# A change to a kernel

A Trainium2 kernel in raw Bass. Each change is traced through the code before it is run; then its result is given, and at the end why.

## The inputs

From the reference program:

~~~python
D_MODEL = 1024
BATCH = 1
SEQ = 256
DEPTH = 2
N_BRANCH = 5
BRANCH_W = D_MODEL // 4
HG_HEADS = 4
HG_DK = BRANCH_W // HG_HEADS
HG_CHUNK = 64
CONF_K = 31
SC_K = 3
AT_HEADS = 4
AT_KV_HEADS = 2
AT_HD = BRANCH_W // AT_HEADS
AT_BLOCK = 128
AT_WINDOW = 128
REL_BUCKETS = 32
REL_MAX_DIST = 128
MEM_LEN = 256
MEM_HEADS = 4
MEM_HD = BRANCH_W // MEM_HEADS
EPS = 1e-6
IN_COLS = (
    BRANCH_W, BRANCH_W, BRANCH_W, BRANCH_W, BRANCH_W,
    BRANCH_W, BRANCH_W, BRANCH_W,
    BRANCH_W, BRANCH_W, BRANCH_W, BRANCH_W,
    BRANCH_W, AT_KV_HEADS * AT_HD, AT_KV_HEADS * AT_HD, BRANCH_W,
    BRANCH_W, BRANCH_W,
)
IN_WIDTH = sum(IN_COLS)
F32 = jnp.float32
HEAD_DIM = 64
ROPE_THETA = 10000.0
Q_BLOCK = 128
LN_EPS = 1e-5
NSA_HEADS = 8
NSA_KV_HEADS = 2
NSA_GROUP = NSA_HEADS // NSA_KV_HEADS
CMP_BLOCK = 32
CMP_STRIDE = 16
CMP_HIDDEN = 2 * HEAD_DIM
SLC_BLOCK = 64
SLC_TOPN = 16
WINDOW = 512
FORCE_BONUS = 1.0e4
MOBA_HEADS = 8
MOBA_BLOCK = 256
MOBA_TOPK = 3
SB_HEADS = 16
def setup_inputs(seed=0):
    out = dict(first_inputs(seed))
    for name, value in second_inputs(seed + 1).items():
        if name != "x":
            out[name + "_2"] = value
    return out
def setup_inputs(seed=0):
    import zlib
    import numpy as np
    out = dict(_drawn_inputs(seed))
    spreads = {}
    factors = {'conf_ln_b': 4.198,
     'attn_sink': 50.099,
     'mem_norm': 4.721,
     'nsa_cmp_pos_k_2': 64.0,
     'nsa_cmp_pos_v_2': 42.163,
     'moe_b_grp_2': 21.747,
     'moe_b_rt_2': 25.899,
     'hg_lb_logits': 2.794,
     'conf_dw_b': 4.245,
     'conf_ln_g': 3.189,
     'hg_onorm': 2.695,
     'rel_bias': 3.022}
    for name, (base, spread) in spreads.items():
        noise = np.random.default_rng([zlib.crc32(name.encode()), seed]).standard_normal(out[name].shape)
        drawn = base * np.exp(spread * noise) if base else spread * noise
        out[name] = jnp.asarray(drawn.astype(out[name].dtype))
    for name, factor in factors.items():
        out[name] = (out[name] * factor).astype(out[name].dtype)
    return out
~~~

## The kernel

This version passes the check below. Parts that the changes do not touch are left out, as marked.

~~~python
import math
from contextlib import ExitStack
import numpy as np
import concourse.bass as bass
from concourse import mybir
F32 = mybir.dt.float32
F32R = mybir.dt.float32r
I32 = mybir.dt.int32
U32 = mybir.dt.uint32
ALU = mybir.AluOpType
ACT = mybir.ActivationFunctionType
AX_X = mybir.AxisListType.X
P = 128
# ... lines 14 to 18 left out
CW = 256
GSLOTS = 8
# ... lines 21 to 23 left out
    half = n_buckets // 2
# ... lines 25 to 37 left out
def nth(seen, signal):
    seen[signal.name] = seen.get(signal.name, 0) + 1
    return seen[signal.name]
def build(nc, io, out_dram, stop=None):
    x_d, mem_d = io["x"], io["mem"]
    DEPTH, D = io["norm_pre"].shape
    S = x_d.shape[1]
    M = mem_d.shape[1]
    W = io["conf_ln_g"].shape[1]
    CONF_K, SC_K = io["conf_dw_w"].shape[1], io["sc_w"].shape[1]
    NBR = io["w_gate"].shape[1]
    AT_HEADS = io["attn_sink"].shape[1]
    REL_BUCKETS = io["rel_bias"].shape[0]
    T, KT, CT = S // P, D // P, W // P
    HD, HID_ = 64, io["moe_w_gate_2"].shape[3]
    HEADS = W // HD
    NCH = D // CW
    assert S == M == 256 and D == 1024 and W == CW == 256 and DEPTH == 2
    ALPHA = float((2 * DEPTH) ** 0.25)
    flat2 = lambda a: a.rearrange("p c n -> p (c n)")
    ctx = ExitStack()
    with ctx:
        sb = lambda name, shape, dt=F32: ctx.enter_context(nc.sbuf_tensor(name, shape, dt))
        sem = lambda name: ctx.enter_context(nc.semaphore(name))
        X = sb("X", [P, T, D])
        hH, hL = (sb(name, [P, KT, S], F32R) for name in ("hH", "hL"))
        SLOTS = 3 * P
# ... lines 65 to 73 left out
        memT, MT = beneath(("memT", [P, KT, M]), ("MT", [P, KT, S]))
        gL, selR, _ = sb("gL", [P, KT, SLOTS], F32R), sb("selR", [P, T, SLOTS], F32R), sb("pad_m", [P, S])
# ... lines 76 to 78 left out
        gH, selT, _ = sb("gH", [P, KT, SLOTS], F32R), sb("selT", [P, 3, S], F32R), sb("pad_b", [P, S])
        YT, = beneath(("YT", [P, NBR, CT, S]))
        yR, _ = sb("yR", [P, 2, D], F32R), sb("pad_y", [P, 512])
# ... lines 82 to 86 left out
        MV = sb("MV", [P, T, W])
# ... lines 88 to 93 left out
        ident, mean64 = early[:, 0:P], early[:, P:2 * P]
# ... lines 95 to 110 left out
        SC = work[:, 1024:3072].rearrange("p (h q n) -> p h q n", h=HEADS, q=4)
# ... lines 112 to 129 left out
        banks = [ctx.enter_context(nc.psum_tensor(f"bank{i}", [P, 512], F32)) for i in range(8)]
# ... lines 131 to 194 left out
        hid = [flat2(L[:, 0]), flat2(L[:, 1])]
        wb_slots = [work[:, 0:2048], pflat[:, 0:2048]]
        made = {}
        filled = [sem(f"bank{i}_filled") for i in range(8)]
        emptied = [sem(f"bank{i}_emptied") for i in range(8)]
        landed = [sem(f"chunk{i}_landed") for i in range(RING + 2)]
        x_loaded = [sem(f"x{t}_loaded") for t in range(T)]
        ident_loaded, m_loaded, early_loaded, rel_loaded, small_loaded, gain_loaded, bias_loaded, sink_loaded, out_stored = map(
            sem, ("ident_loaded", "m_loaded", "early_loaded", "rel_loaded", "small_loaded", "gain_loaded", "bias_loaded", "sink_loaded", "out_stored"))
        consts_made, rstd_ready, normed, tanh_ready, fe_ready, lnf_ready = map(
# ... lines 205 to 212 stand in the diff
        late_loaded, roped, trig_arg, trig_done, gelu_arg, gelu_tanh, gelu_done = map(
            sem, ("late_loaded", "roped", "trig_arg", "trig_done", "gelu_arg", "gelu_tanh", "gelu_done"))
        gelu_bias, ln_rstd, cl_max, cl_exp, cl_ready, w_ready, sp_ln, sp_ready = map(
            sem, ("gelu_bias", "ln_rstd", "cl_max", "cl_exp", "cl_ready", "w_ready", "sp_ln",
                  "sp_ready"))
        rt_arg, rt_exp, rt_arg2, rt_exp2, combine_ready, g_tanh, h_ready = map(
            sem, ("rt_arg", "rt_exp", "rt_arg2", "rt_exp2", "combine_ready", "g_tanh", "h_ready"))
        split_ready, high_ready, rw_split, x_half, half_normed, com_split = map(
            sem, ("split_ready", "high_ready", "rw_split", "x_half", "half_normed", "com_split"))
        mask_made, summed, summed_high, mem_scaled = map(sem, ("mask_made", "summed", "summed_high", "mem_scaled"))
        branch_loaded = [sem(f"branch{i}_loaded") for i in range(2)]
        ve_done, se_done, pool_done = map(sem, ("ve_done", "se_done", "pool_done"))
        uses = [0] * 8
        idle_banks = list(range(8))
        items = {}
        def open_bank(pe, key):
            b = idle_banks.pop(0)
            if uses[b]:
                pe.wait_ge(emptied[b], uses[b])
            uses[b] += 1
            items[key] = (b, uses[b])
            return banks[b]
        def fills(key):
            idle_banks.append(items[key][0])
            splits_by[key] = len(splits)
            return filled[items[key][0]], 1
        def filled_at(key):
            return filled[items[key][0]], items[key][1]
        def empties(key):
            return emptied[items[key][0]], 1
        def emptied_at(key):
            return emptied[items[key][0]], items[key][1]
        def own(signal):
            made[signal.name] = made.get(signal.name, 0) + 1
            return made[signal.name]
        chunks = []
        splits = []
# ... lines 250 to 253 left out
        splits_by = {}
        ends = {}
# ... lines 256 to 288 left out
        def next_split(pe, parts, last_item, width=CW, spare=(False, False), scalar=False, alone=False):
            n = len(splits)
            splits.append(len(chunks))
            new_chunk(parts, last_item, n, width, spare[0])
            slot = GATE_HIGH if alone else oldest(high_order, range(HIGHS + 1 if spare[1] else HIGHS))
            high_slot.append(slot)
            high_prev.append(high_user[slot])
            cast_by_scalar.append(scalar)
            high_user[slot] = last_item
            pe.wait_ge(split_ready, n + 1)
            return high_tile(n), low_tile(splits[n])
        def rows8(w, c0, n, at=0):
            return (at, n, w[:, c0:c0 + n].rearrange("(k p) n -> p k n", p=P))
        PROWS, n_plain = {}, 0
        for l in range(DEPTH):
            for name, n in (("npre", KT // CT), ("nmem", KT // CT), ("dw", CONF_K), ("dwb", 1), ("lng", 1), ("lnb", 1),
# ... lines 305 to 313 left out
        AKV = 13
        BR_HG, BR_CF, BR_SC, BR_AT, BR_MEM = range(5)
        ORDER = (BR_SC, BR_HG, BR_MEM, BR_AT, BR_CF)
        PRE = ("cb", "ca", "cz")
        FILL = (("sc", "sv"), ("sb",), ("sz", "mq"), ("mk",), ("mv", "mz"), ("aq",), ("ak",), ("az",),
                ("hz",))
# ... lines 320 to 326 stand in the diff
        MEAN_AT, VAR_AT, CONF_AT = 7, 10, 12
        TAP_PLAN = [1] * (len(LEVELS) - 1) + [2] * ASTEPS
        TAP_PLAN += [-(-(len(TAPS) - sum(TAP_PLAN)) // MEAN_AT)] * MEAN_AT
# ... lines 330 to 341 left out
        down_done, pads_made, part_done, x_part, half_squared, mean_made = map(
            sem, ("down_done", "pads_made", "part_done", "x_part", "half_squared", "mean_made"))
        HALF = D // 2
        first_weighed, go_ready, ids_ready, mask_ready, sel_ready, xh_ready, xl_ready, sums_turned, early_probs, act_high, s_tanh, hs_high, y_high, first_done, scattered = map(
            sem, ("first_weighed", "go_ready", "ids_ready", "mask_ready", "sel_ready", "xh_ready", "xl_ready", "sums_turned", "early_probs", "act_high", "s_tanh", "hs_high",
# ... lines 347 to 362 left out
        def _(eng):
# ... lines 364 to 379 left out
            def turned_tile(tag, t):
                for half in range(2):
# ... lines 382 to 384 left out
                    for k in range(KT // 2):
                        kk = half * KT // 2 + k
                        last = nc.tensor.transpose(ps[:, k * P:(k + 1) * P], X[:, t, kk * P:(kk + 1) * P], ident)
                    last.then_inc(*fills((tag, t, half)))
            def standing_highs(dst, t, part, tiles_, first):
                w_h, w_l = tiles_
# ... lines 391 to 414 left out
            def columns(key, parts, token_major=False, width=CW, arrivals=None, spare=(False, False), scalar=False, mid=None):
                w_h, w_l = (a.rearrange("p (k n) -> p k n", k=KT) for a in next_split(eng, parts, key, width, spare, scalar))
                ps = open_bank(eng, key)
                if arrivals:
                    highs_first(ps[:, 0:S], lambda k: w_h[:, k, 0:P], lambda k: w_l[:, k, 0:P], arrivals)
                for m in range(1 if arrivals else 0, 2):
                    for k in range(KT):
                        if token_major:
                            terms = [(h[:, k, m * P:(m + 1) * P], w[:, k, 0:width])
                                     for h, w in ((hH, w_h), (hH, w_l), (hL, w_h))]
                        else:
                            terms = [(w[:, k, m * P:(m + 1) * P], h[:, k, :])
                                     for w, h in ((w_h, hH), (w_h, hL), (w_l, hH))]
                        for i, (a, b) in enumerate(terms):
                            last = mm(ps[:, m * CW:m * CW + (width if token_major else S)], a, b,
                                      start=k == 0 and i == 0, stop=k == KT - 1 and i == 2)
# ... lines 431 to 437 stand in the diff
                    rows = w[part * HALF:(part + 1) * HALF, c0 + c * 512:c0 + (c + 1) * 512]
                    tiles_[part] = [a.rearrange("p (k n) -> p k n", k=KT // 2) for a in next_split(
                        eng, [(0, None, rows.rearrange("(k p) n -> p k n", p=P))], ends_at,
                        spare=(False, near_end is not None and part == 1), scalar=2 * c + part in scalar)]
                    wide_split[name, l, c, part] = len(splits) - 1
                def products(part, t):
                    key = (name, l, c, t)
                    w_h, w_l = tiles_[part]
                    if part == 0:
                        ps[t] = open_bank(eng, key)
                    for k in range(KT // 2):
# ... lines 449 to 454 stand in the diff
                            last = mm(ps[t][:, :], a[:, kk, t * P:(t + 1) * P], b[:, k, :], start=kk == 0 and i == 0,
                                      stop=kk == KT - 1 and i == 2)
                    closed(part, t, last)
                def closed(part, t, last):
                    if part:
                        last.then_inc(*fills((name, l, c, t)))
                    elif t == T - 1:
                        last.then_inc(part_done, 1)
                        ends[name, l, c, "part"] = part_done, own(part_done)
                def arriving(part, t):
                    if part == 0:
                        turned_tile(tag, t)
                        ps[t] = open_bank(eng, (name, l, c, t))
                        for _ in range(1 + t):
# ... lines 469 to 504 left out
            for j in range(CT):
                last = nc.tensor.transpose(ps[:, j * P:j * P + n_rows], PR[0:n_rows, j * P:(j + 1) * P],
                                           ident[0:n_rows, 0:n_rows])
            last.then_inc(*fills("params"))
            for l in range(DEPTH):
                transposes(("hT", l), XN, half_normed, normed)
                def project(key, arrivals=None):
                    w_in, w_kv, c0 = io["w_in"][l], io["w_mem_kv"][l], AKV * W
                    if key == "mk":
                        eng.wait_ge(mem_scaled, (l + 1) * KT)
                        memory_columns((key, l), [rows8(w_kv, 0, W)], False)
                    elif key == "mv":
                        memory_columns((key, l), [rows8(w_kv, W, W)], True)
                    else:
                        columns((key, l), [rows8(w_in, c0 if key == "ak" else COL[key] * W, W)], key == "hi", arrivals=arrivals, scalar=key in LEVEL_CAST)
                    if key in LEVEL_CAST:
                        level_split[key, l] = len(splits) - 1
# ... lines 522 to 530 stand in the diff
                    both = [open_bank(eng, ("lev", l, i, par)) for par in range(2)]
                    for hh in range(2):
                        for q in range(2):
# ... lines 534 to 565 left out
                def att_transpose(i):
                    eng.wait_ge(probs_ready, nth(pe, probs_ready))
# ... lines 568 to 598 left out
                if l == 0:
                    eng.wait_ge(m_normed, nth(pe, m_normed))
# ... lines 601 to 641 left out
                for n in ORDER:
# ... lines 643 to 646 left out
                    b = l * NBR + g // NCH
                    eng.wait_ge(branch_loaded[b % 2], 16 * (b // 2 + 1))
                    wb = wb_slots[b % 2].rearrange("p (k n) -> p k n", k=CT)
# ... lines 650 to 660 stand in the diff
                        if g == MEAN_AT:
                            eng.wait_ge(conv_ready, nth(pe, conv_ready))
                            key = ("cmean", l)
                            ps = open_bank(eng, key)
                            for j in range(CT):
                                last = mm(ps[:, 0:S], meanW[:, :], convc[:, j * S:(j + 1) * S], start=j == 0, stop=j == CT - 1)
                            last.then_inc(*fills(key))
                        if g == VAR_AT:
                            eng.wait_ge(cf_sq, nth(pe, cf_sq))
                            key = ("cvar", l)
                            ps = open_bank(eng, key)
                            for j in range(CT):
                                last = mm(ps[:, 0:S], meanW[:, :], QL[0][:, j * S:(j + 1) * S], start=j == 0,
# ... lines 674 to 681 stand in the diff
            w_ab = io["ab_w_in_2"][0]
            HW_ = 2 * HD
            o_kc, o_vc, o_ks, o_vs, o_kw, o_vw = (NSA_H * HD + KV * HD * i for i in range(6))
# ... lines 685 to 694 left out
            for done in (x_half, x_part, x_ready):
                eng.wait_ge(done, nth(pe, done))
            transposes(("xT", 0), X, x_half, x_ready, x_part)
# ... lines 698 to 836 left out
            def moe(l):
# ... lines 838 to 962 left out
                def front(i, first=None, second=None, between=()):
# ... lines 964 to 979 left out
                    for c in range(2):
                        parts = [(HID * a, HID, (name, l, who, half * c, half * (c + 1)))
                                 for a, name in enumerate(("moe_w_gate_2", "moe_w_up_2"))]
                        w_h, w_l = (a.rearrange("p (k n) -> p k n", k=half) for a in next_split(
# ... lines 984 to 987 left out
                        for k in range(half):
                            kk = half * c + k
# ... lines 990 to 1009 left out
                def down(i, between=None):
                    if not dense(i):
                        q = "ABC".index(SEQ[i][0])
                        closes = i == last_of[q]
                        w_h, w_l = down_weights(i, ("y", l, q, 1) if closes else ("down", l, i))
# ... lines 1015 to 1031 left out
                    w_h, w_l = down_weights(i, ("acc", l, T - 1, 1) if ends_all else ("down", l, i))
# ... lines 1033 to 1154 left out
        def _(sp):
# ... lines 1156 to 1166 left out
            for i, (parts, _, _, _) in enumerate(chunks):
                if raw_prev[i] is not None:
                    sp.wait_ge(*done_at(raw_prev[i]))
                for at, n, src in parts:
                    if isinstance(src, tuple):
                        src = expert_rows(*src)
                    dst = raw_tile(i).rearrange("p (k n) -> p k n", k=src.shape[1])
                    if n is not None:
                        dst = dst[:, :, at:at + n]
                    sp.dma_start(dst, src).then_inc(landed[raw_slot[i]], 16)
# ... lines 1177 to 1179 left out
            sp.dma_start(out_dram[0, P:S, 0:HALF], X[:, 1, 0:HALF]).then_inc(out_stored, 16)
            sp.wait_ge(x_ready, n_x)
            sp.dma_start(out_dram[0, P:S, HALF:], X[:, 1, HALF:]).then_inc(out_stored, 16)
            sp.wait_ge(out_stored, 48)
        @block.gpsimd
        def _(eng):
# ... lines 1186 to 1206 left out
            eng.dma_start(rel_d.ap().rearrange("h p n -> p h n"), relwide).then_inc(rel_stored, 16)
            eng.wait_ge(rel_stored, 16)
# ... lines 1209 to 1211 left out
            for l in range(DEPTH):
# ... lines 1213 to 1215 left out
                for b, n in enumerate(ORDER):
                    if b < 2:
                        eng.wait_ge(*filled_at(("ho", l)))
                    else:
                        eng.wait_ge(*filled_at(("br", l, NCH * (b - 1) - 1)))
                    slot = (l * NBR + b) % 2
                    eng.dma_start(wb_slots[slot].rearrange("p (k n) -> p k n", k=CT),
# ... lines 1223 to 1229 stand in the diff
            eng.wait_ge(x_ready, nth(po, x_ready))
            eng.wait_ge(x_ready, nth(po, x_ready))
            eng.dma_start(late_c, io["const_late"]).then_inc(late_loaded, 16)
# ... lines 1233 to 1245 left out
            for i in range(2 * DEPTH):
                if i == 0:
                    eng.wait_ge(*emptied_at(("out", DEPTH - 1, 1, T - 1)))
                else:
# ... lines 1250 to 1261 left out
                    eng.wait_ge(x_ready, nth(po, x_ready))
# ... lines 1263 to 1267 left out
        def _(eng):
            ac = {}
# ... lines 1270 to 1272 left out
            eng.dma_start(ident, io["const_early"][:, 0:P]).then_inc(ident_loaded, 16)
            eng.dma_start(PR[0:n_rows, :], io["param_rows"]).then_inc(small_loaded, 16)
            def rms_stats(src, dst, n, signal, at=0, arrives=lambda t: None):
                q, ln, r = (small[:, at + 2 * i:at + 2 * i + 2] for i in range(3))
                for t in range(T):
                    one = slice(t, t + 1)
                    arrives(t)
                    act(dst[:, t, :], src[:, t, :], ACT.Square, accum_out=q[:, one]).then_inc(se_done, 1)
# ... lines 1281 to 1285 left out
            def copy_out(key, dst, width=512, scale=1.0, part=P):
                eng.wait_ge(*filled_at(key))
                ps = banks[items[key][0]]
                act(dst, ps[0:part, 0:width], ACT.Copy, scale=scale).then_inc(*empties(key))
            def tanh_out(key, dst, then):
                eng.wait_ge(*filled_at(key))
                ps = banks[items[key][0]]
                act(dst, ps[:, :], ACT.Tanh, scale=0.5).then_inc(then, 1)
                eng.wait_ge(then, own(then))
            def gained(tag, name, l):
                for i in range(KT // 2):
                    eng.wait_ge(*filled_at((tag, i)))
                    ps = banks[items[(tag, i)][0]]
                    for k in range(2):
                        kk = 2 * i + k
# ... lines 1301 to 1308 left out
            for l in range(DEPTH):
# ... lines 1310 to 1343 left out
                def projected(key):
# ... lines 1345 to 1353 left out
                    elif key == "ak":
# ... lines 1355 to 1359 left out
                        act(VT[0], ps[:, S:2 * S], ACT.Copy).then_inc(*empties(("ak", l)))
                    elif key not in ("ca", "sv"):
                        dst = dict(sc=sct, sb=sbb, mq=mq, mk=mk, mv=flat3(MV[:, :, :]), aq=aq)[key]
                        copy_out((key, l), dst, scale=HD ** -0.5 if key in ("mq", "aq") else 1.0)
                def level_high(key):
                    n = level_split[key, l]
                    eng.wait_ge(*landed_at(splits[n]))
                    eng.wait_ge(*done_at(high_prev[n]))
                    act(high_tile(n), raw_tile(splits[n]), ACT.Copy).then_inc(act_high, 1)
# ... lines 1369 to 1371 left out
                def gate(g):
                    n = l * len(GATE_SEQ) + g
                    if n >= GSLOTS:
                        m = n - GSLOTS
                        eng.wait_ge(*emptied_at(("br", m // len(GATE_SEQ), m % len(GATE_SEQ))))
                    if n == 0:
                        eng.wait_ge(rel_stored, 16)
                    eng.wait_ge(*filled_at(("gate", l, g)))
                    ps = banks[items[("gate", l, g)][0]]
                    act(gates[:, n % GSLOTS, :], ps[:, :], ACT.Tanh, scale=0.5).then_inc(*empties(("gate", l, g)))
                for i in range(len(LEVELS)):
                    if LEVELS[i]:
                        eng.wait_ge(level_diff, nth(ac, level_diff))
# ... lines 1385 to 1407 left out
                act(KL[1], ps[:, :], ACT.Copy).then_inc(se_done, 1)
# ... lines 1409 to 1414 left out
                for i in range(ASTEPS):
                    if i < 2 * HEADS:
                        eng.wait_ge(max_ready, nth(ac, max_ready))
                        src = flat2(L[:, i % 2])
# ... lines 1419 to 1428 left out
                            ins = act(esink[:, 0:T], negm[:, 0:T], ACT.Exp, bias=sinkb[:, k:k + 1])
                        if i < HEADS:
                            ins.then_inc(*empties(("qk", l, i)))
# ... lines 1432 to 1439 stand in the diff
                        ps = banks[items[("hms", l)][0]]
                        act(KL[0], ps[:, :], ACT.Ln, bias=cst[:, 0:1]).then_inc(*empties(("hms", l)))
                        eng.wait_ge(*emptied_at(("hms", l)))
# ... lines 1443 to 1446 left out
                def gate_high(g):
                    if g >= len(GATE_SEQ):
                        return
                    n = gate_split[l, g]
                    eng.wait_ge(*landed_at(splits[n]))
# ... lines 1452 to 1466 stand in the diff
                act(QL[0][:, 0:S], ps[:, 0:S], ACT.Ln, bias=cst[:, 0:1]).then_inc(*empties(("cvar", l)))
                eng.wait_ge(*emptied_at(("cvar", l)))
                act(QL[0][:, 0:S], QL[0][:, 0:S], ACT.Exp, scale=-0.5).then_inc(cf_rstd, 1)
                eng.wait_ge(cf_rstd, own(cf_rstd))
                eng.wait_ge(cf_n, nth(ac, cf_n))
# ... lines 1472 to 1489 stand in the diff
                squares = stat[:, 0:2 * T].rearrange("p (t c) -> p t c", t=T)
                scrap = flat2(PT[:, 0])
                for c in range(2):
                    for t in range(T):
                        key, one = ("out", l, c, t), slice(t, t + 1)
# ... lines 1495 to 1501 left out
                        act(small[:, 2 + t:3 + t], squares[:, t, 1:2], ACT.Ln, scale=1.0 / D,
# ... lines 1503 to 1510 left out
            def ln_rsqrt(t):
                if t == 0:
                    load_table(LN_EXP)
                eng.wait_ge(mean_made, nth(ac, mean_made))
# ... lines 1515 to 1517 left out
                act(stat[:, 8 + t:9 + t], stat[:, 6 + t:7 + t], ACT.Ln, scale=1.0 / D, bias=cst[:, 2:3]).then_inc(se_done, 1)
# ... lines 1519 to 1521 left out
            def plain(tag):
                for i in range(KT // 2):
                    eng.wait_ge(*filled_at((tag, i)))
                    ps = banks[items[(tag, i)][0]]
                    act(flat2(hH[:, 2 * i:2 * i + 2, :]), ps[:, :], ACT.Copy).then_inc(high_ready, 1)
                    eng.wait_ge(high_ready, own(high_ready))
            def plain_tile(tag, t):
                for half in range(2):
                    eng.wait_ge(*filled_at((tag, t, half)))
                    ps = banks[items[(tag, t, half)][0]]
                    act(hH[:, half * KT // 2:(half + 1) * KT // 2, t * P:(t + 1) * P], ps[:, :].rearrange("p (k n) -> p k n", n=P),
                        ACT.Copy).then_inc(high_ready, 1)
                    eng.wait_ge(high_ready, own(high_ready))
            def mix_high(l, c, part):
                n = wide_split["mix", l, c, part]
                eng.wait_ge(*landed_at(splits[n]))
                if high_prev[n] is not None:
                    eng.wait_ge(*done_at(high_prev[n]))
                act(high_tile(n), raw_tile(splits[n]), ACT.Copy).then_inc(act_high, 1)
                eng.wait_ge(act_high, own(act_high))
            eng.wait_ge(x_ready, nth(ac, x_ready))
            plain(("xT", 0))
            eng.wait_ge(pads_made, nth(ac, pads_made))
            eng.wait_ge(*filled_at(("rope", 0)))
            ps = banks[items[("rope", 0)][0]]
            act(raw[0][:, 0:S], ps[:, 0:S], ACT.Copy).then_inc(se_done, 1)
# ... lines 1548 to 1553 left out
            eng.wait_ge(trig_arg, nth(ac, trig_arg))
# ... lines 1555 to 1559 left out
            def compressed(c):
                eng.wait_ge(*filled_at(("cmp", c)))
                ps = banks[items[("cmp", c)][0]]
                act(cmpb[:, c:c + 1], ps[:, KV * NC_:KV * NC_ + 1], ACT.Copy).then_inc(gelu_bias, 1)
                eng.wait_ge(gelu_bias, own(gelu_bias))
                eng.wait_ge(gelu_arg, nth(ac, gelu_arg))
# ... lines 1566 to 1770 left out
        def _(eng):
# ... lines 1772 to 1774 left out
            def split_for(key, ahead=1):
                split_upto(min(len(splits), (splits_by[key] if key else 0) + ahead))
            def split_upto(upto):
                for n in range(done_splits[0], upto):
                    _, _, _, width = chunks[splits[n]]
# ... lines 1780 to 1803 left out
            def low_tile_parts(tag, t):
                for half in range(2):
                    eng.wait_ge(high_ready, nth(ve, high_ready))
                    ks, cols = slice(half * KT // 2, (half + 1) * KT // 2), slice(t * P, (t + 1) * P)
# ... lines 1808 to 1832 left out
            flat = lambda a: a.rearrange("p c n -> p (c n)")
# ... lines 1834 to 1869 left out
            for l in range(DEPTH):
# ... lines 1871 to 1952 left out
                def level_prepare(i):
# ... lines 1954 to 1963 left out
                    for d_, a_, c_ in ((0, af, af), (1, ab, bx)):
                        mid = blk(a_)[:, :, h - 1:h].to_broadcast([P, nb, 2 * h])
# ... lines 1966 to 1983 left out
                def level_scores(i):
                    h = LEVELS[i]
                    eng.wait_ge(early_loaded, 16)
                    for par in range(2):
# ... lines 1988 to 1991 left out
                        dst = SC[:, 2 * par:2 * par + 2]
# ... lines 1993 to 2024 left out
                def softmax_back(i):
# ... lines 2026 to 2036 left out
                    ins.then_inc(probs_ready, 1)
                    eng.wait_ge(probs_ready, own(probs_ready))
# ... lines 2039 to 2090 left out
                def conformer_end():
                    split_for(("cvar", l))
                    eng.wait_ge(cf_rstd, nth(ve, cf_rstd))
                    tt(cc, cc, QL[0][:, 0:S].unsqueeze(1).to_broadcast([P, CT, S]), ALU.mult).then_inc(ve_done, 1)
                    eng.wait_ge(ve_done, own(ve_done))
                    for j in range(CT):
# ... lines 2097 to 2100 left out
                    split_for(("gate", l, len(GATE_SEQ) - 2), 2)
                    eng.wait_ge(cf_e, nth(ve, cf_e))
                    stt(QL[0], QL[0], 1.0, convc, ALU.add, ALU.mult).then_inc(ve_done, 1)
                    eng.wait_ge(ve_done, own(ve_done))
                    y = flat(YT[:, BR_CF])
# ... lines 2106 to 2117 stand in the diff
                        conformer_centre()
                    if g == CONF_AT:
                        conformer_end()
                    split_for(("gate", l, g))
                    eng.wait_ge(*emptied_at(("gate", l, g)))
                    split_for(("br", l, g))
# ... lines 2124 to 2130 stand in the diff
                    eng.wait_ge(*emptied_at(("br", l, g)))
                    if not first:
# ... lines 2133 to 2143 stand in the diff
                    cols = slice(c * 512, (c + 1) * 512)
                    for t in range(T):
                        key = ("out", l, c, t)
                        split_for(key, 2 if (c, t) == (0, 1) else 1)
                        eng.wait_ge(half_squared, nth(ve, half_squared))
                        if c == 0:
                            ts(stat[:, 12 + t:13 + t], squares[:, t, 0:1], 1.0 / D, EPS, ALU.mult, ALU.add).then_inc(ve_done, 1)
                            eng.wait_ge(ve_done, own(ve_done))
                        stt(XN[:, t, cols], banks[items[key][0]][:, :], 0.5, gain[:, 0, cols], ALU.mult, ALU.mult).then_inc(*empties(key))
# ... lines 2153 to 2156 left out
                        for d0, d1, done in ((0, D, x_half),) if t == 0 else ((0, HALF, x_part), (HALF, D, x_ready)):
# ... lines 2158 to 2161 left out
            def layer_norm(sources, n, tag=None, next_split_=None):
                eng.wait_ge(gain_loaded, 16 * (DEPTH + 2 * (n + 1)))
                sums = stat[:, 0:2 * T].rearrange("p (t c) -> p t c", t=T)
                def residual(key, t, c, ahead):
                    cols = slice(c * 512, (c + 1) * 512)
# ... lines 2167 to 2207 left out
            v.tensor_copy(maskR[:, 0, :], ident).then_inc(ve_done, 1)
# ... lines 2209 to 2266 left out
            for i, dst in enumerate(dsts):
# ... lines 2268 to 2282 left out
                else:
                    for h in range(KV):
                        for a in range(2):
                            d = a if i == 0 else 0
                            rows = slice(h * HD, (h + 1) * HD)
# ... lines 2288 to 2311 left out
            def soft_back(i):
                two = stat[:, 8 * (i % 4):8 * (i % 4) + 16].rearrange("p (b n) -> p b n", b=2)
# ... lines 2314 to 2317 left out
                for b in range(2):
                    kind, h = SOFT[i + b]
                    late = att[(i + b) % 4].rearrange("p (t n) -> p t n", t=T)[:, 1, :]
# ... lines 2321 to 2379 left out
            def moe(l):
# ... lines 2381 to 2395 left out
                wide = lambda a, n: a.unsqueeze(2).to_broadcast([P, T, n])
# ... lines 2397 to 2609 left out
def shape_constants(HD, T, S, N_BUCKETS, CMP_BLOCK, CMP_STRIDE, N_EXP):
# ... lines 2611 to 2622 left out
        for at, e in enumerate(experts + [0, 1]):
            table[e, b, at] = 1.0
        table[:, b, N_EXP:N_EXP + len(experts)] = experts
    late = [turn, p >= c, later[:, 0], later[:, 1, P:], table]
# ... lines 2627 to 2634 left out
    flat = lambda parts: np.concatenate([np.asarray(a, np.float32).reshape(P, -1) for a in parts], 1)
# ... lines 2636 to 2642 left out
def packed(inputs):
    arrays = {name: np.ascontiguousarray(inputs[name]) for name in _INS}
    D, W = arrays["x"].shape[2], arrays["conf_ln_g"].shape[1]
    rows = []
# ... lines 2647 to 2660 left out
    HD, S, n_exp = arrays["hg_onorm"].shape[1], arrays["x"].shape[1], arrays["moe_w_gate_2"].shape[1]
# ... lines 2662 to 2664 left out
def kernel(**inputs):
# ... lines 2666 to 2668 left out
    arrays, io = {}, {}
    for name, a in packed(inputs).items():
        arrays[f"in_{name}"] = a
        io[name] = nc.dram_tensor(f"in_{name}", a.shape, mybir.dt.from_np(a.dtype), kind="ExternalInput").ap()
# ... lines 2673 to 2676 left out
~~~

## The check

Each version is built for the chip and then run in the instruction-level simulator with its race detector on. The run must end, and the outputs must be finite and agree with the reference within bounds. A version can fail by a data race, a semaphore race, a deadlock, NaN or inf, wrong values, a read of memory that it has not written, or a refusal by the build. The simulator fills memory that was never written with NaN and refuses most reads of bytes that still belong to an earlier tile. The race detector takes semaphore waits and drains, with what follows from them, as order. Queue order serves between TensorE's matmuls and transposes, except in the row-tile case below; on another engine it does not order a compute instruction's write after an earlier compute instruction's read, whatever the distance. It also counts as data races, when nothing orders them, two engines on one PSUM bank and 32-partition quadrant, reads included; two matmuls from different row tiles of one tiling mode into one bank and quadrant; and two Pool instructions in which different Q7 cores both read or both write the same 16 partitions, the cores being counted from each operand's start partition. A wait on an engine's compute instruction covers its earlier compute instructions. Most reads of SBUF or PSUM bytes last written under another tensor's name are refused, padding included.

## Change 1, to the kernel above

~~~diff
--- before.py
+++ after.py
@@ -205,8 +205,8 @@
             sem, ("consts_made", "rstd_ready", "normed", "tanh_ready", "fe_ready", "lnf_ready"))
         level_diff, level_exp, level_ops, h_rstd, y_ready, conv_ready = map(
             sem, ("level_diff", "level_exp", "level_ops", "h_rstd", "y_ready", "conv_ready"))
-        x_ready, merged, max_ready, soft_exp, probs_ready, rel_stored, m_rstd, m_normed = map(
-            sem, ("x_ready", "merged", "max_ready", "soft_exp", "probs_ready", "rel_stored", "m_rstd",
+        x_ready, max_ready, soft_exp, probs_ready, rel_stored, m_rstd, m_normed = map(
+            sem, ("x_ready", "max_ready", "soft_exp", "probs_ready", "rel_stored", "m_rstd",
                   "m_normed"))
         cf_sq, cf_rstd, cf_n, cf_e, lb_exp, lb_in = map(
             sem, ("cf_sq", "cf_rstd", "cf_n", "cf_e", "lb_exp", "lb_in"))
@@ -320,7 +320,7 @@
         LEVEL_CAST = ("sc", "sv", "sb", "sz", "mq", "mz", "aq", "ak", "az", "hz")
         COL = dict(hq=0, hf=1, hb=2, hi=3, hz=4, ca=5, cb=6, cz=7, sb=8, sc=9, sv=10, sz=11, aq=12, az=14, mq=15,
                    mz=16)
-        GATE_SEQ = [(n, j) for n in ORDER for j in range(NCH)]
+        GATE_SEQ = [(n, c, t) for n in ORDER for c in range(2) for t in range(T)]
         LEVELS = [128, 64, 32, 16, 8, 4, 2, 1, 0]
         ASTEPS = 2 * HEADS + 2
         TAPS = [(j, k) for j in range(CT) for k in range(CONF_K)]
@@ -431,7 +431,7 @@
                     if m == 0 and mid is not None:
                         mid()
                 last.then_inc(*fills(key))
-            def wide(name, l, c, w, c0=0, arrivals=None, mid=None, scalar=(), near_end=None, tag=None):
+            def wide(name, l, c, w, c0=0, arrivals=None, mid=None, scalar=(), near_end=None, tag=None, late=None):
                 ps, tiles_ = {}, {}
                 def part_of(part):
                     ends_at = (name, l, c, T - 1) if part else (name, l, c, "part")
@@ -449,6 +449,10 @@
                         kk = part * KT // 2 + k
                         if arrivals and t == 0 and kk * len(arrivals) % KT == 0:
                             eng.wait_ge(*arrivals[kk * len(arrivals) // KT])
+                        if late is not None and k == 0:
+                            eng.wait_ge(*emptied_at(("mg", l, part * T + t)))
+                        if late is not None and part == 0 and t == T - 1 and k % 2 == 0:
+                            late(T + k // 2)
                         if near_end is not None and (part, t, k) == (1, T - 1, KT // 2 - 1):
                             near_end()
                         for i, (a, b) in enumerate(((hH, w_h), (hH, w_l), (hL, w_h))):
@@ -522,9 +526,35 @@
                     if key == "az":
                         turn_values(("ak", l), ("av", l), VT[0])
                 def gate(g):
-                    n, j = GATE_SEQ[g]
-                    columns(("gate", l, g), [rows8(io["w_gate"][l, n], j * CW, CW)], scalar=g >= GSLOTS + 2)
+                    n, c, part = GATE_SEQ[g]
+                    keys = [("gate", l, g - part + t) for t in range(T)]
+                    ends_at = keys[-1] if part else ("gate half", l, g)
+                    rows = io["w_gate"][l, n][part * HALF:(part + 1) * HALF, c * 512:(c + 1) * 512]
+                    w_h, w_l = (a.rearrange("p (k n) -> p k n", k=KT // 2) for a in next_split(
+                        eng, [(0, None, rows.rearrange("(k p) n -> p k n", p=P))], ends_at, scalar=g >= GSLOTS + 2))
                     gate_split[l, g] = len(splits) - 1
+                    for t in range(T):
+                        ps = banks[items[keys[t]][0]] if part else open_bank(eng, keys[t])
+                        for k in range(KT // 2):
+                            kk = part * KT // 2 + k
+                            for i, (a, b) in enumerate(((hH, w_h), (hH, w_l), (hL, w_h))):
+                                last = mm(ps[:, :], a[:, kk, t * P:(t + 1) * P], b[:, k, :], start=kk == 0 and i == 0,
+                                          stop=kk == KT - 1 and i == 2)
+                        if part:
+                            last.then_inc(*fills(keys[t]))
+                    if part:
+                        splits_by[keys[0]] = len(splits) - 1
+                    else:
+                        last.then_inc(part_done, 1)
+                        ends[ends_at] = part_done, own(part_done)
+                def turn_merged(j):
+                    c, t = j // T, j % T
+                    eng.wait_ge(summed, nth(pe, summed))
+                    ps = open_bank(eng, ("mg", l, j))
+                    for k in range(KT // 2):
+                        at = t * D + c * 512 + k * P
+                        last = nc.tensor.transpose(ps[:, k * P:(k + 1) * P], flat2(MT[:, :, :])[:, at:at + P], ident)
+                    last.then_inc(*fills(("mg", l, j)))
                 def level(i):
                     eng.wait_ge(level_ops, nth(pe, level_ops))
                     K_, Q_ = KL[i % 2], QL[i % 2]
@@ -650,11 +680,13 @@
                     for j in range(NCH):
                         key = ("br", l, g)
                         ps = open_bank(eng, key)
-                        for m in range(2):
-                            for k in range(CT):
-                                last = mm(ps[:, m * S:(m + 1) * S], wb[:, k, (2 * j + m) * P:(2 * j + m + 1) * P],
-                                          YT[:, n, k, :], start=k == 0, stop=k == CT - 1)
+                        c, t = j // T, j % T
+                        for k in range(CT):
+                            last = mm(ps[:, :], YT[:, n, k, t * P:(t + 1) * P], wb[:, k, c * 512:(c + 1) * 512],
+                                      start=k == 0, stop=k == CT - 1)
                         last.then_inc(*fills(key))
+                        if n == ORDER[-1] and j >= T:
+                            turn_merged(j - T)
                         g += 1
                         if g + GSLOTS - 1 < len(GATE_SEQ):
                             gate(g + GSLOTS - 1)
@@ -674,8 +706,7 @@
                                           stop=j == CT - 1)
                             last.then_inc(*fills(key))
                 for c in range(2):
-                    wide("out", l, c, io["w_out"][l], scalar=(1, 2, 3),
-                         arrivals=[(merged, nth(pe, merged)) for _ in range(NCH)] if c == 0 else None)
+                    wide("out", l, c, io["w_out"][l], scalar=(0, 1, 2, 3), late=turn_merged if c == 0 else None)
             raw_user[LATE] = ("out", DEPTH - 1, 0, T - 1)
             if stop == "block1":
                 return
@@ -1223,7 +1254,7 @@
                                   io["w_branch"][l, n].rearrange("(k p) n -> p k n", p=P))\
                         .then_inc(branch_loaded[slot], 16)
                 if l == 0:
-                    eng.wait_ge(merged, NCH)
+                    eng.wait_ge(*emptied_at(("mg", 0, NCH - 1)))
                     scale_memory(1)
             if stop == "block1":
                 return
@@ -1432,8 +1463,9 @@
                         else:
                             ins.then_inc(soft_exp, 1)
                             eng.wait_ge(soft_exp, own(soft_exp))
-                    if i < GSLOTS:
-                        gate(i)
+                    if i < GSLOTS and i % T:
+                        for t in range(T):
+                            gate(i - i % T + t)
                     if i == 1:
                         load_table(LN_EXP)
                         eng.wait_ge(*filled_at(("hms", l)))
@@ -1452,15 +1484,18 @@
                     eng.wait_ge(*done_at(high_prev[n]))
                     act(high_tile(n), raw_tile(splits[n]), ACT.Copy).then_inc(act_high, 1)
                     eng.wait_ge(act_high, own(act_high))
+                def gates_of(g):
+                    if g % T:
+                        for t in range(T):
+                            gate(g - g % T + t)
+                    gate_high(g + 2)
                 for g in range(GSLOTS, GSLOTS + MEAN_AT):
-                    gate(g)
-                    gate_high(g + 2)
+                    gates_of(g)
                 eng.wait_ge(*emptied_at(("cmean", l)))
                 act(QL[0], convc, ACT.Square).then_inc(cf_sq, 1)
                 eng.wait_ge(cf_sq, own(cf_sq))
                 for g in range(GSLOTS + MEAN_AT, GSLOTS + VAR_AT):
-                    gate(g)
-                    gate_high(g + 2)
+                    gates_of(g)
                 load_table(LN_EXP)
                 eng.wait_ge(*filled_at(("cvar", l)))
                 ps = banks[items[("cvar", l)][0]]
@@ -1472,18 +1507,20 @@
                 act(QL[0], convc, ACT.Tanh, scale=0.5).then_inc(cf_e, 1)
                 eng.wait_ge(cf_e, own(cf_e))
                 for g in range(GSLOTS + VAR_AT, len(GATE_SEQ)):
-                    gate(g)
-                    gate_high(g + 2)
+                    gates_of(g)
                 def wide_high(name, l, c, part):
                     n = wide_split[name, l, c, part]
                     eng.wait_ge(*landed_at(splits[n]))
                     eng.wait_ge(*done_at(high_prev[n]))
                     act(high_tile(n), raw_tile(splits[n]), ACT.Copy).then_inc(act_high, 1)
                     eng.wait_ge(act_high, own(act_high))
-                wide_high("out", l, 0, 1)
+                for part in range(2):
+                    wide_high("out", l, 0, part)
                 for j in range(NCH):
-                    eng.wait_ge(summed, nth(ac, summed))
-                    act(flat2(hH[:, 2 * j:2 * j + 2, :]), flat2(MT[:, 2 * j:2 * j + 2, :]), ACT.Copy).then_inc(summed_high, 1)
+                    c, t = j // T, j % T
+                    eng.wait_ge(*filled_at(("mg", l, j)))
+                    act(hH[:, c * KT // 2:(c + 1) * KT // 2, t * P:(t + 1) * P],
+                        banks[items[("mg", l, j)][0]][:, :].rearrange("p (k n) -> p k n", n=P), ACT.Copy).then_inc(summed_high, 1)
                     eng.wait_ge(summed_high, own(summed_high))
                 load_table(LN_EXP)
                 wide_high("out", l, 1, 0)
@@ -2106,12 +2143,14 @@
                     stt(y, QL[0], 0.25, y, ALU.mult, ALU.mult).then_inc(y_ready, 1)
                     eng.wait_ge(y_ready, own(y_ready))
                 def merged_low(j):
+                    c, t = j // T, j % T
+                    ks, cols = slice(c * KT // 2, (c + 1) * KT // 2), slice(t * P, (t + 1) * P)
                     eng.wait_ge(summed_high, nth(ve, summed_high))
-                    two = slice(2 * j, 2 * j + 2)
-                    tt(flat(hL[:, two, :]), flat(MT[:, two, :]), flat(hH[:, two, :]), ALU.subtract).then_inc(merged, 1)
-                    eng.wait_ge(merged, own(merged))
+                    tt(hL[:, ks, cols], banks[items[("mg", l, j)][0]][:, :].rearrange("p (k n) -> p k n", n=P), hH[:, ks, cols],
+                       ALU.subtract).then_inc(*empties(("mg", l, j)))
                 tmp = flat(L[:, 0])
-                for g, (n, j) in enumerate(GATE_SEQ):
+                for g, (n, c, t) in enumerate(GATE_SEQ):
+                    j = c * T + t
                     if g < MEAN_AT:
                         taps(len(LEVELS) - 1 + ASTEPS + g)
                     if g == MEAN_AT + 1:
@@ -2124,7 +2163,7 @@
                     eng.wait_ge(*filled_at(("br", l, g)))
                     ps = banks[items[("br", l, g)][0]]
                     gs = gates[:, (l * len(GATE_SEQ) + g) % GSLOTS, :]
-                    dst = flat(MT[:, 2 * j:2 * j + 2, :])
+                    dst = flat(MT[:, :, :])[:, t * D + c * 512:t * D + (c + 1) * 512]
                     first = n == ORDER[0]
                     stt(dst if first else tmp, gs, 1.0, ps[:, :], ALU.add, ALU.mult).then_inc(*empties(("br", l, g)))
                     split_for(("br", l, g))
@@ -2133,11 +2172,14 @@
                         done = summed if n == ORDER[-1] else ve_done
                         tt(dst, dst, tmp, ALU.add).then_inc(done, 1)
                         eng.wait_ge(done, own(done))
-                    if n == ORDER[-1] and j:
-                        merged_low(j - 1)
-                    if n == ORDER[-1] and j == 2:
-                        split_for(("br", l, len(GATE_SEQ) - 1), 2)
-                merged_low(NCH - 1)
+                    if g == len(GATE_SEQ) - NCH - 1:
+                        split_for(("br", l, len(GATE_SEQ) - 1), 1)
+                    if n == ORDER[-1] and j == T - 1:
+                        for t_ in range(T):
+                            merged_low(t_)
+                split_for(("br", l, len(GATE_SEQ) - 1), 2)
+                for t_ in range(T):
+                    merged_low(T + t_)
                 squares = stat[:, 0:2 * T].rearrange("p (t c) -> p t c", t=T)
                 eng.wait_ge(gain_loaded, 16 * (l + 1))
                 for c in range(2):
~~~

### Trace

1. Hunks in order.
- `merged` leaves the semaphore list.
- `GATE_SEQ` becomes `(n, c, t)`, still 5*2*2 = 20 entries.
- `wide` gains `late`, which adds waits on `emptied_at(("mg", ...))` and calls during part 0, t = 1.
- PE `gate` now loads a 512-row by 512-column half. The even g opens two banks; the odd g closes both. `turn_merged` is new: it transposes MT into an "mg" bank.
- The "br" matmuls swap operands and give [tokens, 512 columns]. `turn_merged(j - T)` follows br 18 and br 19.
- "out" casts all four parts on ACT and passes `late`.
- Pool waits on the emptying of mg 3 instead of `merged`.
- ACT reads gates in pairs at odd g (`gates_of`), casts out part 0 as well, and copies hH from the mg banks.
- DVE `merged_low` reads the mg bank. MT becomes token-major, and the `split_for` calls move.

2. Shapes. A gate chunk is [128, 4, 512] = 2048 columns, as 8*256 was, and is loaded in the form `wide` already uses. In br, the stationary is `YT[:, n, k, t*P:(t+1)*P]` (128 columns) and the moving is `wb[:, k, c*512:(c+1)*512]`. The Trainium skill (TensorE) allows a 512-column moving operand for all dtypes, and 512 fp32 is one bank. The largest MT index is 1024+512+384+128 = 2048, the tile's width. Legal.

3. Values. Gate and br now share the token x column layout, with t the token block and c the column half. `dst` is `t * D + c * 512`. `turn_merged(j)` reads that same span with c = j//2, t = j%2, and turns block k into `ps[:, k*P:]`. ACT writes it to `hH[:, c*4:(c+1)*4, t*P:(t+1)*P]`, so channel block c*4+k matches. `merged_low` writes the same slices of hL. Each gate bank has `start` only at kk = 0, i = 0 and `stop` at kk = 7. The br groups between the halves use other banks, so no `first_mm` clears the open sums.

4. Does the split order still feed PE? `fills` sets `splits_by` of the odd gate to a count including its split. The even key is then overwritten with `len(splits) - 1`, which counts through the even split. `split_for(("gate", l, 8))` with one ahead therefore reaches split 9, which gate 8 now needs. PE order is br 0, gate 8, br 1, gate 9. Before waiting for br 0, DVE runs `split_for(("br", l, 0))`, which reaches gate 8; before br 1 it reaches gate 9. No gap.

5. ACT at g = 8 only runs `gate_high(10)`. At g = 9 it runs gate 8, gate 9, `gate_high(11)`. DVE needs split 10 at br 2 and split 11 at br 3. Gates 8 and 9 wait for br 0 and br 1 to be emptied, which needs gates 0 and 1 but not gates 8 and 9. The even half's end is recorded in `ends[ends_at]` as a `part_done` count, the form `(name, l, c, "part")` already takes. The body of `done_at` and the number of high slots are left out.

6. Banks in the main loop. The fill order is br0, br1, g8, g9, br2, br3, g10, g11, and so on. br 4 takes br0's bank, gate 12 takes those of br1 and g8, and br 5 takes g9's. ACT empties g8 and g9 in `gates_of(9)`. At g = 7, gate 14 holds two banks; cmean takes g11's bank, emptied in `gates_of(11)`. br 8 takes br5's, and gate 16 takes g12's and g13's, emptied in `gates_of(13)`, before ACT waits for cmean. No starvation there.

7. Gate 14 now moves past the cmean wait on ACT. Does DVE need it earlier? DVE empties cmean at g = 8 after needing gates 0 to 7 but not gate 14, so `cf_sq` follows. PE waits for `cf_sq` at g = 10, after gate 17. ACT's gates 16 and 17 need br 8 and br 9, issued earlier. Then cvar is filled and ACT proceeds. The loop is open.

8. The sharpest ordering question is `conformer_end` at g = 12. `split_for(("gate", l, 18), 2)` reaches out(0,0), now cast on ACT, and this stands before DVE's wait for `cf_e`. ACT reaches `wide_high("out", l, 0, 0)` after cf_n, the tanh, and gates 18 and 19. Those gates wait for br 10 and br 11, which DVE has emptied, and for gate 19, whose split came at `split_for(("br", l, 11))`. PE issues gate 19 right after br 11. The cf_n increment lies in unprinted lines, in the block ahead of this split. DVE stalls but is released. The `act_high` order is gates 10 to 19, then out parts 0 and 1, matching split order.

9. Merge end. DVE at g = 17 signals summed 2, then waits for `summed_high` of j = 0. PE reaches `turn_merged(0)` after br 18, whose bank was gate 18's, and `turn_merged(1)` after br 19, whose bank was br 12's. Neither needs DVE past g = 17. ACT first casts out(0,1), whose slot users are earlier gates or out(0,0). If that user were out(0,0), ACT would block on a product waiting for mg 0. Before the change ACT also cast out(0,1) ahead of its summed copies, and that product also needed merged data, so the slots already kept those two parts apart.

10. `wide` with `late`: part 0, t = 0 waits for mg 0; t = 1 waits for mg 1, then k = 0 calls `late(2)` and k = 2 calls `late(3)`. DVE reaches summed 3 and 4 after `merged_low(1)`, needing only br 18 and br 19. It then splits out(0,1) and runs `merged_low(2)` and `merged_low(3)`. Part 1 waits for mg 2 and mg 3, whose items exist by then. If PE asks for the second split before part 0's products, DVE can still supply it, since that split precedes `merged_low(2)`. No cycle.

11. Races. ACT overwrites hH after `filled_at(("mg", l, j))`, a PE instruction later than every gate matmul, and a wait covers earlier ones. DVE writes hL after `summed_high`, so it inherits that order. While PE reads hH columns of kk 0..3, ACT and DVE write kk 4..7. In each mg bank the chain is PE write, ACT read, `summed_high`, DVE read, `empties`; the next PE use waits for it. The DVE subtract has one PSUM input.

12. MT. PE reads after `summed`, incremented by DVE's add, so the bytes are written under MT's own name. Layer 1's first write to MT follows DVE's wait for `summed_high`, which follows the transposes. Pool's wait on mg 3's emptying covers the same reads `merged` did. PE's `nth(pe, summed)` runs 1..4, then 5..8.

13. Attention steps: ACT reads gates 0 and 1 at i = 1, after gate 1, which it waited for at that step before. The extra bank held over one step meets qk and other banks whose PE lines are left out.

14. Forecast: no printed line yields a fault. The riskiest new access is ACT's overwrite of hH from mg 0, closed by `eng.wait_ge(*filled_at(("mg", l, j)))`. The main residual risk is a bank or slot deadlock in the unprinted attention steps.

Verdict before the run: it passes the check (chance of passing: 77 in 100).

### Result

The version passed the check. It also gave the right result on a Trainium2 chip.

## Why change 1 passed

A near version deadlocked:

~~~text
DeadlockException: Deadlock detected!
simulate(): machine quiescent with 19 timeline(s) still parked — deadlock:
  core 0 I-10221: parked on SemWait { wait: SyncWait { sync_type: semaphore, id: 104, ant_name: Some("bank4_filled"), wait_mode: sem_ge_imm, wait_value: Some(19), wait_reg: None }, receive_overhead_ns: 8 }
  core 0 I-12878: parked on SemWait { wait: SyncWait { sync_type: semaphore, id: 140, ant_name: Some("level_exp"), wait_mode: sem_ge_imm, wait_value: Some(14), wait_reg: None }, receive_overhead_ns: 7 }
[cut]
~~~

From that version to this one:

~~~diff
--- before.py
+++ after.py
@@ -206,6 +206,6 @@
         level_diff, level_exp, level_ops, h_rstd, y_ready, conv_ready = map(
             sem, ("level_diff", "level_exp", "level_ops", "h_rstd", "y_ready", "conv_ready"))
-        x_ready, merged, max_ready, soft_exp, probs_ready, rel_stored, m_rstd, m_normed = map(
-            sem, ("x_ready", "merged", "max_ready", "soft_exp", "probs_ready", "rel_stored", "m_rstd",
+        x_ready, max_ready, soft_exp, probs_ready, rel_stored, m_rstd, m_normed = map(
+            sem, ("x_ready", "max_ready", "soft_exp", "probs_ready", "rel_stored", "m_rstd",
                   "m_normed"))
         cf_sq, cf_rstd, cf_n, cf_e, lb_exp, lb_in = map(
@@ -1255,5 +1255,5 @@
                         .then_inc(branch_loaded[slot], 16)
                 if l == 0:
-                    eng.wait_ge(merged, NCH)
+                    eng.wait_ge(*emptied_at(("mg", 0, NCH - 1)))
                     scale_memory(1)
             if stop == "block1":
~~~

The change takes away the only printed increment of `merged`: `merged_low` no longer ends in `.then_inc(merged, 1)` but in `.then_inc(*empties(("mg", l, j)))`. Every consumer of the old signal must follow it. The easiest one to miss is on Pool, outside the merge itself: before `scale_memory(1)` it stood at `eng.wait_ge(merged, NCH)`.

Here it waits on `eng.wait_ge(*emptied_at(("mg", 0, NCH - 1)))`. Its bank and count come from `items`, entered by `open_bank(eng, ("mg", l, j))` in `turn_merged`, and DVE's last `merged_low` of layer 0 meets it.

The near version kept the Pool wait on `merged`. With nothing raising it to 4, Pool never reaches `scale_memory(1)`, and PE's layer-1 "mk" wait, `eng.wait_ge(mem_scaled, (l + 1) * KT)`, asks for 16. The two parked instructions printed, on `bank4_filled` 19 and `level_exp` 14, are likely downstream waiters in layer 1; the printed part of the message does not name Pool's wait or its pair. The hunk that differs does: a wait for an increment that no longer exists. The rule comes from the code: a `wait_ge` passes only if some instruction still increments that semaphore far enough.

The trace in hindsight. The forecast was right. Step 12 touched the deciding place: "Pool's wait on mg 3's emptying covers the same reads `merged` did". It treated that wait as an order on reads and did not follow the liveness question, namely that `merged` has lost its increment and that layer 1's "mk" depends on Pool going on.

The bank walk in step 6 recounts correctly.

Steps 5, 9 and 13 leaned on left-out lines: the body of `done_at`, the slot users and the attention steps' banks. The simulator run settles those deadlock doubts for this version, and the separate chip run gave the right result.

To carry over. When a change moves a producer's increment from one semaphore to another, list every wait on the old one across all engines, including those far from the edited stage, and check that each now waits on something still incremented to its count.
